# A change to a kernel

A Trainium2 kernel in Tile for eight cores. Each change is traced through the code before it is run; then its result is given, and at the end why.

## The inputs

From the reference program:

~~~python
D_MODEL = 1024
BATCH = 1
SEQ = 1024
DEPTH = 1
CHUNK = 64
BLOCK_Q = 128
SB_HEADS = 8
SB_HEAD_DIM = 64
SB_WIDTH = SB_HEADS * SB_HEAD_DIM
DIFF_HEADS = 4
DIFF_HEAD_DIM = 64
DIFF_WIDTH = DIFF_HEADS * 2 * DIFF_HEAD_DIM
REL_BUCKETS = 32
REL_MAX_DIST = 128
D_FF = 4 * D_MODEL
N_BRANCHES = 2
IN_COLS = 3 * SB_WIDTH + 3 * DIFF_WIDTH + N_BRANCHES * D_MODEL
NORM_EPS = 1e-6
kernel_name = "hybrid_stickbreak_diffattn_block"
_drawn_inputs = setup_float32
def setup_float32(seed: int = 0) -> dict:
    key = jax.random.key(0)
    ks = jax.random.split(key, 20)
    f32 = jnp.float32
    def w(k, shape, fan_in):
        return jax.random.normal(k, shape, f32) * (fan_in ** -0.5)
    def gain(k, shape):
        return 1.0 + 0.02 * jax.random.normal(k, shape, f32)
    return {
        "x": jax.random.normal(ks[0], (BATCH, SEQ, D_MODEL), f32),
        "w_in": w(ks[1], (DEPTH, D_MODEL, IN_COLS), D_MODEL),
        "w_sb_out": w(ks[2], (DEPTH, SB_WIDTH, D_MODEL), SB_WIDTH),
        "w_diff_out": w(ks[3], (DEPTH, DIFF_WIDTH, D_MODEL), DIFF_WIDTH),
        "w_o": w(ks[4], (DEPTH, D_MODEL, D_MODEL), D_MODEL),
        "lambda_q1": 0.1 * jax.random.normal(ks[5], (DEPTH, DIFF_HEAD_DIM), f32),
        "lambda_k1": 0.1 * jax.random.normal(ks[6], (DEPTH, DIFF_HEAD_DIM), f32),
        "lambda_q2": 0.1 * jax.random.normal(ks[7], (DEPTH, DIFF_HEAD_DIM), f32),
        "lambda_k2": 0.1 * jax.random.normal(ks[8], (DEPTH, DIFF_HEAD_DIM), f32),
        "w_subln": gain(ks[9], (DEPTH, 2 * DIFF_HEAD_DIM)),
        "rel_bias": 0.5 * jax.random.normal(ks[10], (REL_BUCKETS, DIFF_HEADS), f32),
        "g_pre_mix": gain(ks[11], (DEPTH, D_MODEL)),
        "g_post_mix": gain(ks[12], (DEPTH, D_MODEL)),
        "g_pre_mlp": gain(ks[13], (DEPTH, D_MODEL)),
        "g_post_mlp": gain(ks[14], (DEPTH, D_MODEL)),
        "w_up": w(ks[15], (DEPTH, D_MODEL, D_FF), D_MODEL),
        "w_down": w(ks[16], (DEPTH, D_FF, D_MODEL), D_FF),
    }
def setup_float32(seed=0):
    import zlib
    import numpy as np
    out = dict(_drawn_inputs(seed))
    spreads = {}
    factors = {'lambda_q1': 64.0,
     'w_subln': 4.401,
     'g_post_mix': 10.551,
     'g_pre_mlp': 12.679,
     'g_post_mlp': 18.233}
    for name, (base, spread) in spreads.items():
        noise = np.random.default_rng([zlib.crc32(name.encode()), seed]).standard_normal(out[name].shape)
        drawn = base * np.exp(spread * noise) if base else spread * noise
        out[name] = __import__('jax').numpy.asarray(drawn.astype(out[name].dtype))
    for name, factor in factors.items():
        out[name] = (out[name] * factor).astype(out[name].dtype)
    return out
def setup_inputs():
    return {k: jnp.asarray(v).astype(jnp.bfloat16) for k, v in setup_float32(0).items()}
~~~

## The kernel

This version passes the check below.

~~~python
import contextlib
import concourse.bass as bass
import concourse.tile as tile
from concourse import mybir
from concourse.libnrt import PhysicalAddress
from concourse.replica_groups import get_dma_mask_from_physical, logical_to_physical_core_id
F32 = mybir.dt.float32
BF = mybir.dt.bfloat16
AF = mybir.ActivationFunctionType
OP = mybir.AluOpType
AX = mybir.AxisListType
POOL = mybir.EngineType.Pool
ALL = [list(range(8))]
EPS = 1e-6
STARTS = [0, 1, 2, 3, 4, 5, 6, 7, 8, 12, 16, 23, 32, 46, 64, 91]
def input_shard_spec():
    return {
        "x": (None, ("core_a", "core_b", "hbm"), None),
        "rel_bias": (None, ("core_a", "core_b")),
        "w_up": (None, None, "hbm"),
        "w_down": (None, "hbm", None),
    }
def route(arm, rank):
    phys = logical_to_physical_core_id(int(arm.logical) - int(arm.logical) % 8 + rank)
    pa = PhysicalAddress.from_phys(phys)
    mask = get_dma_mask_from_physical(arm.pa.phys, phys)
    return dict(pid=pa.pnc, routing_id=pa.rid, dma_engine_mask=mask), bin(mask).count("1")
def kernel(tc, ins, outs):
    nc = tc.nc
    out = outs[0]
    x = ins["x"]
    w_in = ins["w_in"]
    pe, act, dve, pool = nc.tensor, nc.scalar, nc.vector, nc.gpsimd
    act.preload_act_table_set("natural_log_exp_and_others")
    st = contextlib.ExitStack()
    with st:
        cst = st.enter_context(tc.sbuf_pool(name="cst", bufs=1))
        sm = st.enter_context(tc.sbuf_pool(name="sm", bufs=2))
        early = contextlib.ExitStack()
        wk = early.enter_context(tc.sbuf_pool(name="wk", bufs=2))
        ps = st.enter_context(tc.psum_pool(name="ps", bufs=1))
        dram = st.enter_context(tc.tile_pool(name="dram", bufs=1, space=bass.MemoryType.DRAM))
        def bank(shape, dt, name):
            return ps.tile(shape, dt, name=name, tag="bank", bufs=7)
        ident = cst.tile([128, 128], BF, name="ident")
        pool.memset(ident[:], 1.0)
        pool.affine_select(ident[:], ident[:], pattern=[[1, 128]], compare_op=OP.is_equal, fill=0.0, base=0, channel_multiplier=-1)
        identf = cst.tile([128, 128], F32, name="identf")
        onesf = cst.tile([128, 128], F32, name="onesf")
        dve.memset(onesf[:], 1.0)
        epsc = cst.tile([128, 1], F32, name="epsc")
        dve.memset(epsc[:], EPS)
        xown = cst.tile([128, 1024], BF, name="xown")
        nc.sync.dma_start(out=xown[:], in_=x[0, :, :])
        gcol = cst.tile([17, 128], BF, name="gcol")
        nc.sync.dma_start(out=gcol[0:8, :], in_=ins["g_pre_mix"][0, :].rearrange("(k p) -> k p", p=128))
        nc.sync.dma_start(out=gcol[8:16, :], in_=ins["g_pre_mlp"][0, :].rearrange("(k p) -> k p", p=128))
        nc.sync.dma_start(out=gcol[16:17, :], in_=ins["w_subln"][0:1, :])
        pid = nc.partition_id()
        wA = cst.tile([128, 8, 128], BF, name="wA")
        wB = cst.tile([128, 8, 128], BF, name="wB")
        wV = cst.tile([128, 8, 128], BF, name="wV")
        def wcols(off, n):
            return w_in[0, :, bass.ds(off, n)].rearrange("(k p) n -> p k n", p=128)
        nc.sync.dma_start(out=wA[:, :, 0:64], in_=wcols(pid * 64, 64))
        nc.sync.dma_start(out=wA[:, :, 64:128], in_=wcols(pid * 64 + 1536, 64))
        nc.sync.dma_start(out=wB[:, :, 0:64], in_=wcols(pid * 64 + 512, 64))
        nc.sync.dma_start(out=wB[:, :, 64:128], in_=wcols(pid * 64 + 2048, 64))
        tab0 = cst.tile([1, 32], BF, name="tab0")
        nc.sync.dma_start(out=tab0[:], in_=ins["rel_bias"][:, 0:1].rearrange("b o -> o b"))
        wsb = cst.tile([128, 4, 1024], BF, name="wsb")
        wG = cst.tile([128, 8, 2048], BF, name="wG", tag="wG")
        wdf = cst.tile([128, 4, 1024], BF, name="wdf")
        wo = cst.tile([128, 8, 1024], BF, name="wo")
        wup = cst.tile([128, 8, 2048], BF, name="wup")
        gpostB = cst.tile([128, 1024], BF, name="gpostB")
        gpmB = cst.tile([128, 1024], BF, name="gpmB")
        lams = []
        for n in ("lambda_q1", "lambda_k1", "lambda_q2", "lambda_k2"):
            lt = cst.tile([128, 64], BF, name="l_" + n)
            lams.append((lt, ins[n][0:1, :].to_broadcast([128, 64])))
        queue = []
        paced = []
        def sync_dep(a, b):
            tc.add_manual_dep(a.ins, b.ins.name, mybir.DependencyInfo(mybir.DependencyClass.Sync, mybir.DependencyReason.DATA), reason="pace")
        def pload(dst, src, first=None):
            d = nc.sync.dma_start(out=dst, in_=src)
            if first is not None:
                sync_dep(d, first)
            if paced:
                tc.add_manual_dep(d.ins, paced[-1].ins.name, mybir.DependencyInfo(mybir.DependencyClass.NoSync, mybir.DependencyReason.DATA), reason="order")
            if len(paced) >= 3:
                sync_dep(d, paced[-3])
            paced.append(d)
            return d
        def load_rest(first):
            pload(wV[:, :, 0:64], wcols(pid * 64 + 1024, 64), first)
            pload(wV[:, :, 64:128], wcols(pid * 64 + 2560, 64))
            for k in range(8):
                pload(wG[:, k, :], w_in[0, 128 * k:128 * k + 128, 3072:5120])
            for k in range(2):
                pload(wsb[:, 2 * k:2 * k + 2, :], ins["w_sb_out"][0, 256 * k:256 * k + 256, :].rearrange("(k p) n -> p k n", p=128))
            for lt, src in lams:
                pload(lt[:], src)
            for k in range(2):
                pload(wdf[:, 2 * k:2 * k + 2, :], ins["w_diff_out"][0, 256 * k:256 * k + 256, :].rearrange("(k p) n -> p k n", p=128))
            for k in range(4):
                pload(wo[:, 2 * k:2 * k + 2, :], ins["w_o"][0, 256 * k:256 * k + 256, :].rearrange("(k p) n -> p k n", p=128))
            pload(gpostB[:], ins["g_post_mix"][0:1, :].to_broadcast([128, 1024]))
            for k in range(2):
                pload(wup[:, k, :], ins["w_up"][0, 128 * k:128 * k + 128, :])
        ntri = cst.tile([128, 128], BF, name="ntri")
        pool.memset(ntri[:], -1.0)
        pool.affine_select(ntri[:], ntri[:], pattern=[[-1, 128]], compare_op=OP.is_ge, fill=0.0, base=0, channel_multiplier=1)
        nones = cst.tile([128, 128], BF, name="nones")
        pool.memset(nones[:], -1.0)
        cap = cst.tile([128, 128], BF, name="cap")
        pool.memset(cap[:], 3.0e38)
        pool.affine_select(cap[:], cap[:], pattern=[[1, 128]], compare_op=OP.is_gt, fill=0.0, base=0, channel_multiplier=-1)
        hTs = [cst.tile([128, 8, 4, 128], BF, name="hT%d" % i, tag="hT%d" % i) for i in range(2)]
        zb = cst.tile([128, 512], BF, name="zb")
        dve.memset(zb[:], 0.0)
        def warm(n):
            wb = bank([128, 512], F32, "wb")
            for _ in range(n):
                pe.matmul(wb[:], lhsT=zb[:, 0:128], rhs=zb[:], start=True, stop=True)
        qTs = cst.tile([128, 1024], BF, name="qTs")
        qTd = cst.tile([128, 1024], BF, name="qTd")
        dve.memset(qTs[64:128, :], 0.0)
        dve.memset(qTd[0:64, :], 0.0)
        kT = cst.tile([128, 1024], BF, name="kT")
        V = cst.tile([128, 3, 8, 64], BF, name="V")
        lcum = cst.tile([128, 1024], BF, name="lcum")
        dve.memset(lcum[:], 0.0)
        yps = ps.tile([128, 8, 64], F32, name="yps", tag="acc", bufs=1)
        def rms_rstd(ss, scale, name, bias=None, w=1):
            r = sm.tile([128, w], F32, name=name)
            act.activation(r[:], ss, AF.Ln, scale=scale, bias=epsc[:] if bias is None else bias)
            act.activation(r[:], r[:], AF.Exp, scale=-0.5)
            return r
        PEe, ACTe, DVEe = (mybir.EngineType.PE, mybir.EngineType.Activation, mybir.EngineType.DVE)
        order = contextlib.ExitStack()
        order.enter_context(tc.manual_schedule(engines={PEe, ACTe, DVEe}))
        dve.tensor_copy(identf[:], ident[:])
        ss = sm.tile([128, 1], F32, name="ss")
        warm(5)
        junk = wk.tile([128, 1024], BF, name="P", bufs=3)
        act.activation(junk[:], xown[:], AF.Square, accum_out=ss[:])
        r = rms_rstd(ss[:], 1.0 / 1024, "rstd")
        pt = [bank([128, n, 128], BF, "pt") for n in (4, 4)]
        gps = bank([128, 32], BF, "gps")
        for k in range(8):
            pe.transpose(pt[k // 4][:, k % 4, :], xown[:, 128 * k:128 * k + 128], ident[:])
            if k == 2:
                pe.transpose(gps[:, 0:17], gcol[:], ident[0:17, 0:17])
        gT = cst.tile([128, 17], BF, name="gT")
        dve.tensor_copy(gT[:], gps[:, 0:17])
        gTf = cst.tile([128, 16], F32, name="gTf")
        dve.tensor_copy(gTf[:], gps[:, 0:16])
        subw = cst.tile([128, 1], F32, name="subw")
        xg = cst.tile([128, 8, 128], BF, name="xg")
        dve.tensor_tensor(xg[:, 0:4, :], pt[0][:], gT[:, 0:4].unsqueeze(2).to_broadcast([128, 4, 128]), OP.mult)
        for k in range(4, 8):
            act.activation(xg[:, k, :], pt[1][:, k - 4, :], AF.Copy, scale=gTf[:, k:k + 1])
        rall = cst.tile([128, 8, 132], F32, name="rall")
        pay = cst.tile([128, 132], F32, name="pay")
        dve.memset(pay[:, 128:132], 0.0)
        hown = cst.tile([128, 8, 128], BF, name="hown")
        with tc.collective(replica_groups=ALL, shared_outs=[hTs[0][:], hTs[1][:], rall[:]], sems=3, stream="h") as cc:
            incs = []
            for i in range(2):
                incs.append(cc.remote_dma_broadcast_einops(hTs[i][:].rearrange("p r k c -> p r (k c)"), xg[:, 4 * i:4 * i + 4, :].rearrange("p k c -> p (k c)"), remote_sem=cc.sems[i], repeat="R p f -> S p R f"))
            sem2 = cc.sems[2]
            dg = cst.tile([128, 128], F32, name="dg")
            dve.tensor_scalar(dg[:], identf[:], r[:], None, OP.mult)
            prs = bank([128, 128], F32, "prs")
            pe.matmul(prs[:], lhsT=onesf[:], rhs=dg[:], start=True, stop=True)
            warm(14)
            dve.tensor_copy(pay[:, 0:128], prs[:])
            dve.tensor_copy(pay[:, 128:129], r[:])
            inc2 = cc.remote_dma_broadcast_einops(rall[:], pay[:], remote_sem=sem2, repeat="R p f -> S p R f")
            dve.tensor_tensor(hown[:], xg[:], pay[:, 0:128].unsqueeze(1).to_broadcast([128, 8, 128]), OP.mult)
            dve.tensor_scalar(subw[:], gT[:, 16:17], 0.8, None, OP.mult)
            tab = cst.tile([1, 32], F32, name="tab")
            tabf = cst.tile([1, 32], F32, name="tabf")
            dve.tensor_copy(tabf[:], tab0[:])
            dve.tensor_scalar(tab[:], tabf[:], tabf[0:1, 15:16], None, OP.subtract)
            gvec = cst.tile([1, 384], BF, name="gvec")
            dve.memset(gvec[:], 0.0)
            for b in range(16):
                lo = STARTS[b]
                hi = STARTS[b + 1] - 1 if b < 15 else 255
                if b < 15:
                    dve.tensor_copy(gvec[0:1, 255 - hi:255 - lo + 1], tab[0:1, b:b + 1].to_broadcast([1, hi - lo + 1]))
                lo2, hi2 = max(lo, 1), min(hi, 63)
                if hi2 >= lo2:
                    dve.tensor_copy(gvec[0:1, 255 + lo2:255 + hi2 + 1], tab[0:1, 16 + b:17 + b].to_broadcast([1, hi2 - lo2 + 1]))
            gd = dram.tile([1, 384], BF, name="gd")
            nc.gpsimd.dma_start(out=gd[:], in_=gvec[:])
            brev = cst.tile([128, 256], BF, name="brev")
            gap = gd[:]
            nc.gpsimd.dma_start(out=brev[:], in_=bass.AP(gap.tensor, gap.offset, [[1, 128], [1, 256]]))
            pool.memset(brev[64:128, 192:256], -1.0e30)
            jrev = cst.tile([128, 128], BF, name="jrev")
            pool.memset(jrev[:], 1.0)
            pool.affine_select(jrev[:], jrev[:], pattern=[[1, 128]], compare_op=OP.is_equal, fill=0.0, base=-127, channel_multiplier=1)
            for i in range(2):
                cc.wait_inc(cc.sems[i], incs[i], acquire=[hTs[i][:]])
            cc.wait_inc(sem2, inc2, acquire=[rall[:]])
        last = {}
        PRI = {
            ('qk', 0): 0.18, ('v', 0): 0.34, ('g', 0): 0.97, ('qk', 1): 0.16, ('v', 1): 0.09, ('g', 1): 1.2,
            ('qk', 2): 0.16, ('v', 2): 0.09, ('g', 2): 1.04, ('qk', 3): 0.16, ('v', 3): 0.31, ('g', 3): 1.91,
            ('df', 0): 0.64, ('sb', 0, 0): 0.26, ('sb', 0, 1): 0.52, ('df', 1): 0.62, ('sb', 1, 0): -0.24, ('sb', 1, 1): 0.14,
            ('df', 2): 0.71, ('sb', 2, 0): 0.07, ('sb', 2, 1): 0.34, ('df', 3): 0.63, ('sb', 3, 0): 0.04, ('sb', 3, 1): 0.02,
            ('df', 4): 0.19, ('sb', 4, 0): 2.66, ('sb', 4, 1): 0.04, ('df', 5): 0.29, ('sb', 5, 0): -0.29, ('sb', 5, 1): 0.01,
            ('df', 6): 0.28, ('sb', 6, 0): 0.93, ('sb', 6, 1): 0.04, ('df', 7): 0.3, ('sb', 7, 0): 1.79, ('sb', 7, 1): -0.01,
            'lam': 1.26, 'so': 0.86, 'vx': 2.82, 'm': 0.38, 'lc': -0.0,
        }
        ALLOW = {"bank": 7, "sb": 6, "df": 3}
        FREE = {"pe": 0.0, "act": 0.0, "dve": 0.0}
        slots = {r: [0.0] * n for r, n in ALLOW.items()}
        done = {}
        units = []
        last = {}
        def op(eng, cost, need=(), alloc=None, free=None, sets=(), lat=0.25):
            return dict(eng=eng, cost=cost, need=need, alloc=alloc or {}, free=free or {}, sets=sets, lat=lat)
        def add(name, gen, t=0.0):
            units.append([PRI.get(name, 0.0), gen, next(gen), t])
        def run_units():
            while units:
                best = None
                for u in units:
                    o = u[2]
                    if any(k not in done for k in o["need"]) or any(len(slots[r]) < n for r, n in o["alloc"].items()):
                        continue
                    t = max([u[3], FREE.get(o["eng"], 0.0)] + [done[k] for k in o["need"]])
                    for r, n in o["alloc"].items():
                        t = max(t, sorted(slots[r])[n - 1])
                    key = t + u[0]
                    if best is None or key < best[0]:
                        best = (key, t, u)
                assert best is not None, [u[2] for u in units]
                _, t, u = best
                o = u[2]
                for r, n in o["alloc"].items():
                    slots[r] = sorted(slots[r])[n:]
                end = t + o["cost"]
                if o["eng"] in FREE:
                    FREE[o["eng"]] = end
                for r, n in o["free"].items():
                    slots[r] += [end + 0.2] * n
                for k in o["sets"]:
                    done[k] = end + o["lat"]
                try:
                    u[2] = next(u[1])
                    u[3] = end + (0.08 if u[2]["eng"] == o["eng"] else o["lat"])
                except StopIteration:
                    units.remove(u)
        PC = 0.0005
        def AC(n):
            return 0.07 + 0.00083 * n
        def DC(n):
            return 0.08 + 0.00104 * n
        def u_qk(p):
            c0 = 256 * p
            for i in range(4):
                half = i // 2
                yield op("pe", 1024 * PC, alloc={"bank": 1} if i == 0 else None, need=[("h", half)])
                if i == 0:
                    pab = bank([128, 512], F32, "pab")
                wt, cc0 = (wB, 256) if i % 2 else (wA, 0)
                for k in range(4):
                    last.setdefault("pe", pe.matmul(pab[:, cc0:cc0 + 256], lhsT=wt[:, 4 * half + k, :], rhs=hTs[half][:, 2 * p:2 * p + 2, k, :], start=(i == 0 and k == 0), stop=(half == 1 and k == 3), skip_group_check=True))
            pq = pab[:, 0:256].rearrange("p (t c) -> p t c", t=2)
            pk = pab[:, 256:512].rearrange("p (t c) -> p t c", t=2)
            rs = rall[:, 2 * p:2 * p + 2, 0:128]
            def v2(tile_, lo):
                return tile_[lo:lo + 64, c0:c0 + 256].rearrange("p (t c) -> p t c", t=2)
            yield op("dve", DC(256), sets=[("q", 2 * p), ("q", 2 * p + 1)])
            dve.scalar_tensor_tensor(v2(qTs, 0), pq[0:64], 0.125, rs[0:64], OP.mult, OP.mult)
            yield op("dve", DC(256), sets=[("k", 2 * p), ("k", 2 * p + 1)])
            dve.tensor_tensor(kT[:, c0:c0 + 256].rearrange("p (t c) -> p t c", t=2), pk, rs, OP.mult)
            yield op("dve", DC(256), sets=[("qd", 2 * p), ("qd", 2 * p + 1)], free={"bank": 1})
            dve.scalar_tensor_tensor(v2(qTd, 64), pq[64:128], 0.125, rs[64:128], OP.mult, OP.mult)
        def u_v(p):
            for i in range(4):
                half, u = i // 2, i % 2
                yield op("pe", 512 * PC, alloc={"bank": 1} if i == 0 else None, need=[("wV",), ("h", half)])
                if i == 0:
                    pv = bank([128, 2, 128], F32, "pv")
                for k in range(4):
                    pe.matmul(pv[:, u, :], lhsT=hTs[half][:, 2 * p + u, k, :], rhs=wV[:, 4 * half + k, :], start=(i == 0 and k == 0), stop=(half == 1 and k == 3), skip_group_check=True)
            for u in range(2):
                t = 2 * p + u
                yield op("act", AC(128), sets=[("v", t)], free={"bank": 1} if u else None)
                act.activation(V[:, 0:2, t, :], pv[:, u, :].rearrange("p (a d) -> p a d", a=2), AF.Copy, scale=rall[:, t, 128:129])
        def u_vx():
            yield op("none", 4.0, need=[("v", t) for t in range(8)], sets=[("vd",)])
            with tc.collective(replica_groups=ALL, shared_outs=[V[:, 2]], sems=1, stream="v") as cc:
                (sem,) = cc.sems
                for arm in tc.SwitchCoreId([POOL], n=128):
                    to, n = route(arm, (int(arm.logical) % 8) ^ 1)
                    cc.remote_dma(V[:, 2], V[:, 1], remote_sem=sem, **to)
                cc.wait_inc(sem, 16, acquire=[V[:, 2]])
        def u_lcum(j, c, L, lo, hi):
            n = hi - lo
            need = [("o1", j, c)] + ([("lc", j + 1, c)] if j < 4 * c + 3 else [])
            yield op("dve", 0.07 + 0.00055 * n, need=need, sets=[("lc", j, c)])
            dve.tensor_tensor(lcum[:, lo:hi], lcum[:, lo:hi], L[:, :n], OP.add)
        def u_stick(j, c):
            lo, hi = max(128 * j, 512 * c), 512 * c + 512
            n = hi - lo
            qn = [("q", t) for t in range(lo // 128, hi // 128)]
            yield op("pe", n * PC, need=[("k", j)] + qn, alloc={"bank": 1, "sb": 1})
            z = bank([128, 512], F32, "z")
            pe.matmul(z[:, :n], lhsT=kT[:, 128 * j:128 * j + 128], rhs=qTs[:, lo:hi], start=True, stop=True)
            yield op("act", AC(n))
            e = wk.tile([128, 512], F32, name="e", bufs=6)
            act.activation(e[:, :n], z[:, :n], AF.Exp)
            yield op("act", AC(n), sets=[("ln", j, c)])
            last["ln"] = act.activation(e[:, :n], e[:, :n], AF.Ln, bias=1.0)
            yield op("dve", DC(n))
            L = wk.tile([128, 512], BF, name="L", bufs=6)
            dve.scalar_tensor_tensor(L[:, :n], z[:, :n], 20.0, e[:, :n], OP.max, OP.min)
            diag = lo == 128 * j
            if diag:
                yield op("dve", 0.14)
                dve.tensor_tensor(L[:, 0:128], L[:, 0:128], cap[:], OP.min)
            yield op("pe", n * PC)
            pe.matmul(z[:, :n], lhsT=ntri[:], rhs=L[:, :n], start=False, stop=True, skip_group_check=True)
            if j < 4 * c + 3:
                yield op("pe", n * PC, need=[("lc", j + 1, c)], sets=[("o1", j, c)])
                pe.matmul(z[:, :n], lhsT=nones[:], rhs=lcum[:, lo:hi], start=False, stop=True, skip_group_check=True)
            else:
                done[("o1", j, c)] = 0.0
            if j > 0:
                add("lc", u_lcum(j, c, L, lo, hi), FREE["pe"])
            yield op("act", AC(n), free={"bank": 1})
            w = wk.tile([128, 512], BF, name="w", bufs=6)
            act.activation(w[:, :n], z[:, :n], AF.Exp)
            if diag:
                yield op("dve", 0.14)
                dve.tensor_tensor(w[:, 0:128], w[:, 0:128], cap[:], OP.min)
            first = (j, c) == (7, 1)
            yield op("pe", n // 128 * 64 * PC, need=[("v", j)] + ([] if first else [("pv", 7, 1)]), sets=[("pv", j, c)], free={"sb": 1})
            for a in range(n // 128):
                t = lo // 128 + a
                pe.matmul(yps[:, t, :], lhsT=w[:, 128 * a:128 * a + 128], rhs=V[:, 0, j, :], start=first, stop=(j == 0), skip_group_check=True)
        dsend = cst.tile([128, 8, 128], BF, name="dsend")
        def u_diff(t):
            nk = 128 * (t + 1)
            cks = [(a, min(a + 512, nk)) for a in range(0, nk, 512)]
            nc_ = len(cks)
            ss_ = []
            for i, (a, b) in enumerate(cks):
                yield op("pe", (b - a + 128) * PC, need=[("qd", t), ("bias",)] + [("k", j) for j in range(a // 128, b // 128)] + ([("s", t + 1)] if t < 7 else []), alloc={"bank": 1, "df": 1} if i == 0 else {"bank": 1}, sets=[("s", t)] if i == nc_ - 1 else [])
                s_ = bank([128, 512], F32, "s_")
                ss_.append(s_)
                pe.matmul(s_[:, :b - a], lhsT=qTd[:, 128 * t:128 * t + 128], rhs=kT[:, a:b], start=True, stop=True)
                for o in range(2):
                    kt = t - 1 + o
                    if a <= 128 * kt < b:
                        pe.matmul(s_[:, 128 * kt - a:128 * kt - a + 128], lhsT=jrev[:], rhs=brev[:, 128 * o:128 * o + 128], start=False, stop=True, skip_group_check=True)
            nm = sm.tile([128, 2], F32, name="nm", bufs=4)
            for i, (a, b) in enumerate(cks):
                yield op("dve", DC(b - a))
                dve.tensor_reduce(nm[:, i:i + 1], ss_[i][:, :b - a], AX.X, OP.max, negate=True)
            if nc_ == 2:
                yield op("dve", 0.1)
                dve.tensor_tensor(nm[:, 0:1], nm[:, 0:1], nm[:, 1:2], OP.min)
            P = wk.tile([128, 1024], BF, name="P", bufs=3)
            l = sm.tile([128, 2], F32, name="l", bufs=4)
            for i, (a, b) in enumerate(cks):
                yield op("act", AC(b - a) + 0.1, free={"bank": 1})
                act.activation(P[:, a:b], ss_[i][:, :b - a], AF.Exp, bias=nm[:, 0:1], accum_out=l[:, i:i + 1])
            yield op("pe", nk * PC, alloc={"bank": 1})
            tp = bank([128, 8, 128], BF, "tp")
            for j in range(t + 1):
                pe.transpose(tp[:, j, :], P[:, 128 * j:128 * j + 128], ident[:])
            h = (t + 2) // 2
            PT = wk.tile([128, 8, 128], BF, name="PT", bufs=3)
            yield op("dve", DC(128 * (t + 1)), free={"bank": 1})
            dve.tensor_copy(PT[:, 0:t + 1, :], tp[:, 0:t + 1, :])
            yield op("pe", nk * PC, need=[("vd",)], alloc={"bank": 1})
            o_ = bank([128, 128], F32, "o_")
            for j in range(t + 1):
                pe.matmul(o_[:], lhsT=PT[:, j, :], rhs=V[:, 1:3, j, :], start=(j == 0), stop=(j == t))
            yield op("dve", 0.5, free={"bank": 1, "df": 1}, sets=[("d", t)])
            rl = sm.tile([128, 1], F32, name="rl", bufs=4)
            if nc_ == 2:
                dve.tensor_tensor(l[:, 0:1], l[:, 0:1], l[:, 1:2], OP.add)
            dve.reciprocal(rl[:], l[:, 0:1])
            dve.tensor_scalar(dsend[:, t, :], o_[:], rl[:], None, OP.mult)
        sg = cst.tile([128, 16, 128], BF, name="sg")
        def u_gate(g):
            for m in range(4):
                yield op("pe", 1024 * PC, need=[("wG",)], alloc={"bank": 1} if m == 0 else None)
                if m == 0:
                    pg = bank([128, 4, 128], F32, "pg")
                c = 128 * (4 * g + m)
                for k in range(8):
                    pe.matmul(pg[:, m, :], lhsT=wG[:, k, c:c + 128], rhs=hown[:, k, :], start=(k == 0), stop=(k == 7))
            eg = wk.tile([128, 512], F32, name="e", bufs=6)[:].rearrange("p (m c) -> p m c", m=4)
            yield op("act", AC(512), free={"bank": 1})
            act.activation(eg, pg[:], AF.Exp, scale=-1.0)
            yield op("act", AC(512))
            act.activation(eg, eg, AF.Ln, bias=1.0)
            yield op("act", AC(512), sets=[("g", g)])
            act.activation(sg[:, 4 * g:4 * g + 4, :], eg, AF.Exp, scale=-1.0)
        ysend = cst.tile([128, 8, 64], BF, name="ysend")
        yrecv = cst.tile([128, 8, 64], BF, name="yrecv")
        yT = cst.tile([128, 4, 128], BF, name="yT")
        t1 = cst.tile([128, 8, 128], BF, name="t1")
        def u_sbout():
            yield op("dve", DC(512), need=[("pv", 0, 0), ("pv", 0, 1)])
            dve.tensor_copy(ysend[:], yps[:])
            with tc.collective(replica_groups=ALL, shared_outs=[yrecv[:]], sems=1, stream="a") as cc:
                (sem,) = cc.sems
                inc = cc.remote_dma_broadcast_einops(yrecv[:], ysend[:], remote_sem=sem, rearrange="R p S f -> S p R f")
                cc.wait_inc(sem, inc, acquire=[yrecv[:]])
            yield op("none", 5.0)
            yield op("pe", 512 * PC, alloc={"bank": 1})
            tpy = bank([128, 4, 128], BF, "tpy")
            yr = yrecv[:].rearrange("p (a b) f -> p a (b f)", b=2)
            for a in range(4):
                pe.transpose(tpy[:, a, :], yr[:, a, :], ident[:])
            yield op("dve", DC(512), free={"bank": 1})
            dve.tensor_copy(yT[:], tpy[:])
            for hh in range(2):
                yield op("pe", 2048 * PC, need=[("g", hh)], alloc={"bank": 1})
                psb = bank([128, 4, 128], F32, "psb")
                for nt in range(4):
                    for k in range(4):
                        c = 128 * (4 * hh + nt)
                        pe.matmul(psb[:, nt, :], lhsT=wsb[:, k, c:c + 128], rhs=yT[:, k, :], start=(k == 0), stop=(k == 3))
                yield op("dve", DC(512), free={"bank": 1}, sets=[("t1", hh)])
                sl = slice(4 * hh, 4 * hh + 4)
                dve.tensor_tensor(t1[:, sl, :], sg[:, sl, :], psb[:], OP.mult)
        neglam = cst.tile([128, 1], F32, name="neglam")
        mT = cst.tile([128, 8, 128], BF, name="mT")
        drecv = cst.tile([128, 8, 128], BF, name="drecv")
        def u_dx():
            yield op("none", 0.0, need=[("d", t) for t in range(8)])
            with tc.collective(replica_groups=ALL, shared_outs=[drecv[:]], sems=1, stream="a") as cc:
                (sem,) = cc.sems
                inc = cc.remote_dma_broadcast_einops(drecv[:], dsend[:], remote_sem=sem, rearrange="R p S f -> S p R f")
                cc.wait_inc(sem, inc, acquire=[drecv[:]])
            yield op("none", 2.7)
            dr = drecv[:].rearrange("p (h b) f -> p h b f", b=2)
            yd = wk.tile([128, 512], F32, name="e", bufs=6)[:].rearrange("p (h c) -> p h c", h=4)
            for o in range(2):
                yield op("dve", 0.42)
                ydi = dve.scalar_tensor_tensor(yd[:, :, 64 * o:64 * o + 64], dr[:, :, 1, 64 - 64 * o:128 - 64 * o], neglam[:], dr[:, :, 0, 64 * o:64 * o + 64], OP.mult, OP.add)
            load_down(ydi)
            ydq = wk.tile([128, 512], F32, name="e", bufs=6)[:].rearrange("p (h c) -> p h c", h=4)
            dss = wk.tile([128, 4], F32, name="dss", bufs=1)
            yield op("dve", 0.7, sets=[("dss",)])
            dve.tensor_tensor(ydq[:, 2:4, :], yd[:, 2:4, :], yd[:, 2:4, :], OP.mult)
            dve.tensor_reduce(dss[:, 2:4], ydq[:, 2:4, :], AX.X, OP.add)
            yield op("act", 0.9)
            for h in range(2):
                act.activation(ydq[:, h, :], yd[:, h, :], AF.Square, accum_out=dss[:, h:h + 1])
            drs = rms_rstd(dss[:], 1.0 / 128, "drs", w=4)
            ydn = wk.tile([128, 4, 128], BF, name="ydn", bufs=1)
            yield op("act", 0.4)
            for h in range(2):
                act.activation(ydn[:, h, :], yd[:, h, :], AF.Copy, scale=drs[:, h:h + 1])
            yield op("dve", 0.3)
            dve.tensor_tensor(ydn[:, 2:4, :], yd[:, 2:4, :], drs[:, 2:4].unsqueeze(2).to_broadcast([128, 2, 128]), OP.mult)
            ydT = wk.tile([128, 4, 128], BF, name="ydT", bufs=1)
            tpd = []
            for h in range(2):
                yield op("pe", 0.13, alloc={"bank": 1})
                tpd.append(bank([128, 2, 128], BF, "tpd"))
                for a in range(2):
                    pe.transpose(tpd[h][:, a, :], ydn[:, 2 * h + a, :], ident[:])
            yield op("act", 0.3, free={"bank": 1})
            act.activation(ydT[:, 0:2, :], tpd[0][:], AF.Copy, scale=subw[:])
            yield op("dve", 0.3, free={"bank": 1})
            dve.tensor_scalar(ydT[:, 2:4, :], tpd[1][:], subw[:], None, OP.mult)
            for q_ in range(4):
                yield op("pe", 1024 * PC, alloc={"bank": 1})
                pdf = bank([128, 2, 128], F32, "pdf")
                for nn in range(2):
                    nt = 2 * q_ + nn
                    for k in range(4):
                        pe.matmul(pdf[:, nn, :], lhsT=wdf[:, k, 128 * nt:128 * nt + 128], rhs=ydT[:, k, :], start=(k == 0), stop=(k == 3))
                add("m", u_merge(q_, pdf), FREE["pe"] + 0.2)
        def u_merge(q_, pdf):
            sl = slice(2 * q_, 2 * q_ + 2)
            yield op("dve", 0.55, need=[("t1", q_ // 2), ("g", 2 + q_ // 2)], free={"bank": 1})
            dve.tensor_tensor(mT[:, sl, :], sg[:, 8 + 2 * q_:10 + 2 * q_, :], pdf[:], OP.mult)
            dve.tensor_tensor(mT[:, sl, :], mT[:, sl, :], t1[:, sl, :], OP.add)
        def u_lam():
            lsum = wk.tile([128, 2], F32, name="lsum", bufs=1)
            lj = wk.tile([128, 64], F32, name="lj", bufs=1)
            for i in range(2):
                yield op("dve", 0.3, need=[("lamw",)])
                dve.tensor_tensor(lj[:], lams[2 * i][0][:], lams[2 * i + 1][0][:], OP.mult)
                dve.tensor_reduce(lsum[:, i:i + 1], lj[:], AX.X, OP.add)
            lexp = wk.tile([128, 2], F32, name="lexp", bufs=1)
            yield op("act", 0.1)
            act.activation(lexp[:], lsum[:], AF.Exp)
            yield op("dve", 0.2)
            dve.tensor_tensor(neglam[:], lexp[:, 1:2], lexp[:, 0:1], OP.subtract)
            dve.tensor_scalar(neglam[:], neglam[:], 0.2, None, OP.subtract)
        wdn = cst.tile([128, 16, 1024], BF, name="wdn", tag="wG")
        def load_down(first):
            for k in range(2, 8):
                pload(wup[:, k, :], ins["w_up"][0, 128 * k:128 * k + 128, :], first if k == 2 else None)
            pload(gpmB[:], ins["g_post_mlp"][0:1, :].to_broadcast([128, 1024]))
            for k in range(8):
                pload(wdn[:, 2 * k:2 * k + 2, :], ins["w_down"][0, 256 * k:256 * k + 256, :].rearrange("(k p) n -> p k n", p=128))
        def u_load():
            yield op("none", 0.0, need=[("q", 7)])
            load_rest(last["pe"])
        sticks = [(7, 1), (6, 1), (5, 1), (4, 1), (3, 1), (3, 0), (2, 1), (2, 0), (1, 1), (1, 0), (0, 1), (0, 0)]
        done[("h", 0)] = 0.0
        done[("h", 1)] = 3.0
        done[("bias",)] = 8.0
        done[("wG",)] = 20.0
        done[("wV",)] = 6.5
        add("vx", u_vx())
        add("ld", u_load())
        for i, p in enumerate((3, 2, 1, 0)):
            add(("qk", p), u_qk(p))
            add(("v", p), u_v(p))
        for j, c in sticks:
            add(("sb", j, c), u_stick(j, c))
        for i, t in enumerate(range(7, -1, -1)):
            add(("df", t), u_diff(t))
        add("so", u_sbout())
        add("dx", u_dx())
        done[("lamw",)] = 35.0
        add("lam", u_lam())
        for g in range(4):
            add(("g", g), u_gate(g))
        run_units()
        order.close()
        early.close()
        late = st.enter_context(tc.sbuf_pool(name="late", bufs=1, reuse_waits="tile"))
        po = [bank([128, 512], F32, "po") for _ in range(2)]
        for c, ks in ((0, range(4)), (1, range(4)), (0, range(4, 8)), (1, range(4, 8))):
            for k in ks:
                pe.matmul(po[c][:], lhsT=mT[:, k, :], rhs=wo[:, k, 512 * c:512 * c + 512], start=(k == 0), stop=(k == 7))
        ss1 = late.tile([128, 2], F32, name="ss1")
        junk1 = late.tile([128, 1024], BF, name="junk1")
        pg1 = late.tile([128, 1024], BF, name="pg1")
        for c in range(2):
            sl = slice(512 * c, 512 * c + 512)
            act.activation(junk1[:, sl], po[c][:], AF.Square, accum_out=ss1[:, c:c + 1])
            dve.tensor_tensor(pg1[:, sl], po[c][:], gpostB[:, sl], OP.mult)
        b1 = late.tile([128, 1], F32, name="b1")
        dve.tensor_scalar(b1[:], ss1[:, 0:1], 1.0 / 1024, EPS, OP.mult, OP.add)
        r1 = rms_rstd(ss1[:, 1:2], 1.0 / 1024, "r1", bias=b1[:])
        dr1 = late.tile([128, 128], BF, name="dr1")
        dve.tensor_scalar(dr1[:], ident[:], r1[:], None, OP.mult)
        x2T = late.tile([128, 8, 128], BF, name="x2T")
        cuts = ((0, 2), (2, 5), (5, 8))
        tpx = [bank([128, b - a, 128], F32, "tpx") for a, b in cuts]
        for (a, b), tp_ in zip(cuts, tpx):
            for k in range(a, b):
                pe.matmul(tp_[:, k - a, :], lhsT=xown[:, 128 * k:128 * k + 128], rhs=ident[:], start=(k == a), stop=False, skip_group_check=True)
        for (a, b), tp_ in zip(cuts, tpx):
            for k in range(a, b):
                pe.matmul(tp_[:, k - a, :], lhsT=pg1[:, 128 * k:128 * k + 128], rhs=dr1[:], start=False, stop=True, skip_group_check=True)
            if a == 0:
                for k in range(a, b):
                    act.activation(x2T[:, k, :], tp_[:, k - a, :], AF.Copy, scale=gTf[:, 8 + k:9 + k])
            else:
                dve.tensor_tensor(x2T[:, a:b, :], tp_[:], gT[:, 8 + a:8 + b].unsqueeze(2).to_broadcast([128, b - a, 128]), OP.mult)
        x2 = late.tile([128, 1024], BF, name="x2")
        for c in range(2):
            sl = slice(512 * c, 512 * c + 512)
            dve.scalar_tensor_tensor(x2[:, sl], pg1[:, sl], r1[:], xown[:, sl], OP.mult, OP.add)
        xpT = late.tile([128, 8, 128], BF, name="xpT")
        with tc.collective(replica_groups=ALL, shared_outs=[xpT[:]], sems=1, stream="x") as cc:
            (sem,) = cc.sems
            for arm in tc.SwitchCoreId([POOL], n=128):
                to, n = route(arm, (int(arm.logical) % 8) ^ 1)
                cc.remote_dma(xpT[:], x2T[:], remote_sem=sem, **to)
            cc.wait_inc(sem, 16, acquire=[xpT[:]])
        ss2 = late.tile([128, 1], F32, name="ss2")
        act.activation(junk1[:], x2[:], AF.Square, accum_out=ss2[:])
        r2 = rms_rstd(ss2[:], 1.0 / 1024, "r2")
        r2s = late.tile([128, 1], F32, name="r2s")
        dve.tensor_tensor(r2s[:], r2[:], r2[:], OP.mult)
        r24 = late.tile([128, 1], F32, name="r24")
        dve.tensor_scalar(r24[:], r2s[:], r2s[:], 1.0 / 1024, OP.mult, OP.mult)
        uT = late.tile([128, 2, 16, 128], BF, name="uT")
        def up(slot, src):
            for g in range(4):
                pu = bank([128, 4, 128], F32, "pu")
                for m in range(4):
                    c = 128 * (4 * g + m)
                    for k in range(8):
                        pe.matmul(pu[:, m, :], lhsT=wup[:, k, c:c + 128], rhs=src[:, k, :], start=(k == 0), stop=(k == 7))
                rl_ = late.tile([128, 4, 128], BF, name="rl_", bufs=2)
                act.activation(rl_[:], pu[:], AF.Relu)
                dve.tensor_tensor(uT[:, slot, 4 * g:4 * g + 4, :], rl_[:], rl_[:], OP.mult)
        up(0, x2T)
        up(1, xpT)
        def down(slot, name):
            pd = [bank([128, 512], F32, name) for _ in range(2)]
            for c in range(2):
                for k in range(16):
                    pe.matmul(pd[c][:], lhsT=uT[:, slot, k, :], rhs=wdn[:, k, 512 * c:512 * c + 512], start=(k == 0), stop=(k == 15))
            return pd
        pdp = down(1, "pdp")
        part = late.tile([128, 1024], BF, name="part")
        for c in range(2):
            sl = slice(512 * c, 512 * c + 512)
            act.activation(part[:, sl], pdp[c][:], AF.Copy)
        prv = late.tile([128, 1024], BF, name="prv")
        with tc.collective(replica_groups=ALL, shared_outs=[prv[:]], sems=1, stream="p") as cc:
            (sem,) = cc.sems
            for arm in tc.SwitchCoreId([POOL], n=128):
                to, n = route(arm, (int(arm.logical) % 8) ^ 1)
                cc.remote_dma(prv[:], part[:], remote_sem=sem, **to)
            cc.wait_inc(sem, 16, acquire=[prv[:]])
        mg = late.tile([128, 1024], F32, name="mg")
        ss3 = late.tile([128, 3], F32, name="ss3")
        b3 = late.tile([128, 1], F32, name="b3")
        for i, (a, b) in enumerate(((0, 512), (512, 768), (768, 1024))):
            pdo = bank([128, 512], F32, "pdo")
            n = b - a
            for k in range(16):
                pe.matmul(pdo[:, :n], lhsT=uT[:, 0, k, :], rhs=wdn[:, k, a:b], start=(k == 0), stop=(k == 15))
                if k == 12:
                    pe.matmul(pdo[:, :n], lhsT=ident[:], rhs=prv[:, a:b], start=False, stop=False)
            act.activation(junk1[:, a:b], pdo[:, :n], AF.Square, accum_out=ss3[:, i:i + 1])
            dve.scalar_tensor_tensor(mg[:, a:b], pdo[:, :n], r2s[:], gpmB[:, a:b], OP.mult, OP.mult)
            if i == 1:
                dve.tensor_tensor(b3[:], ss3[:, 0:1], ss3[:, 1:2], OP.add)
                dve.tensor_scalar(b3[:], b3[:], r24[:], EPS, OP.mult, OP.add)
        r3 = rms_rstd(ss3[:, 2:3], r24[:], "r3", bias=b3[:])
        fins = []
        for c in range(2):
            sl = slice(512 * c, 512 * c + 512)
            fin = late.tile([128, 512], BF, name="fin%d" % c)
            dve.scalar_tensor_tensor(fin[:], mg[:, sl], r3[:], x2[:, sl], OP.mult, OP.add)
            fins.append(fin)
        falls = [cst.tile([128, 4, 2, 512], BF, name="fall%d" % c, tag="hT%d" % c) for c in range(2)]
        parts = [falls[c][:, i] for c in range(2) for i in range(4)]
        with tc.collective(replica_groups=ALL, shared_outs=parts, sems=8, stream="g") as cc:
            sems = cc.sems
            for arm in tc.SwitchCoreId([POOL], n=128):
                r = int(arm.logical) % 8
                if r:
                    to, n = route(arm, 0)
                    for c in range(2):
                        cc.remote_dma(falls[c][:, r // 2, r % 2, :], fins[c][:], remote_sem=sems[4 * c + r // 2], **to)
                else:
                    cc.wait_entry_barrier(synchronizes=parts)
                    base = int(arm.logical)
                    me = arm.pa.phys
                    for c in range(2):
                        for i in range(4):
                            tot = 0
                            for q in (2 * i, 2 * i + 1):
                                if q:
                                    src = logical_to_physical_core_id(base + q)
                                    tot += bin(get_dma_mask_from_physical(src, me)).count("1")
                            cc.wait_inc(sems[4 * c + i], tot, acquire=[parts[4 * c + i]])
        with tc.If(pid == 0):
            for c in range(2):
                sl = slice(512 * c, 512 * c + 512)
                nc.sync.dma_start(out=out[0, 0:128, sl], in_=fins[c][:])
                nc.scalar.dma_start(out=out[0, 128:256, sl], in_=falls[c][:, 0, 1, :])
                for i in range(1, 4):
                    eng = nc.sync if i % 2 else nc.scalar
                    eng.dma_start(out=out[0, 256 * i:256 * i + 256, sl].rearrange("(r p) f -> p r f", p=128), in_=falls[c][:, i])
~~~

## The check

Each version is built for the chip and then run in the instruction-level simulator with its race detector on. The run must end, and the outputs must be finite and agree with the reference within bounds. A version can fail by a data race, a semaphore race, a deadlock, NaN or inf, wrong values, a read of memory that it has not written, or a refusal by the build. The simulator fills memory that was never written with NaN and refuses most reads of bytes that still belong to an earlier tile. Tile gives a tile its slot at its first write; tiles of one tag take their slots in the order in which the code first writes them, while other ready work may be reordered; a deadlock over slots is found when the kernel is built.

## Change 1, to the kernel above

~~~diff
--- before.py
+++ after.py
@@ -209,13 +209,13 @@
             cc.wait_inc(sem2, inc2, acquire=[rall[:]])
         last = {}
         PRI = {
-            ('qk', 0): 0.18, ('v', 0): 0.34, ('g', 0): 0.97, ('qk', 1): 0.16, ('v', 1): 0.09, ('g', 1): 1.2,
-            ('qk', 2): 0.16, ('v', 2): 0.09, ('g', 2): 1.04, ('qk', 3): 0.16, ('v', 3): 0.31, ('g', 3): 1.91,
-            ('df', 0): 0.64, ('sb', 0, 0): 0.26, ('sb', 0, 1): 0.52, ('df', 1): 0.62, ('sb', 1, 0): -0.24, ('sb', 1, 1): 0.14,
-            ('df', 2): 0.71, ('sb', 2, 0): 0.07, ('sb', 2, 1): 0.34, ('df', 3): 0.63, ('sb', 3, 0): 0.04, ('sb', 3, 1): 0.02,
-            ('df', 4): 0.19, ('sb', 4, 0): 2.66, ('sb', 4, 1): 0.04, ('df', 5): 0.29, ('sb', 5, 0): -0.29, ('sb', 5, 1): 0.01,
-            ('df', 6): 0.28, ('sb', 6, 0): 0.93, ('sb', 6, 1): 0.04, ('df', 7): 0.3, ('sb', 7, 0): 1.79, ('sb', 7, 1): -0.01,
-            'lam': 1.26, 'so': 0.86, 'vx': 2.82, 'm': 0.38, 'lc': -0.0,
+            ('qk', 0): 0.14, ('v', 0): 0.23, ('g', 0): 1.06, ('qk', 1): 0.08, ('v', 1): 0.15, ('g', 1): 0.79,
+            ('qk', 2): 0.02, ('v', 2): 0.23, ('g', 2): 1.29, ('qk', 3): -0.01, ('v', 3): 0.07, ('g', 3): 1.78,
+            ('df', 0): 0.63, ('sb', 0, 0): 0.66, ('sb', 0, 1): 0.61, ('df', 1): 0.76, ('sb', 1, 0): 0.07, ('sb', 1, 1): 0.52,
+            ('df', 2): 0.63, ('sb', 2, 0): -0.06, ('sb', 2, 1): 0.52, ('df', 3): 0.63, ('sb', 3, 0): 0.03, ('sb', 3, 1): 0.07,
+            ('df', 4): 0.4, ('sb', 4, 0): 1.54, ('sb', 4, 1): 0.13, ('df', 5): 0.45, ('sb', 5, 0): 2.8, ('sb', 5, 1): -0.11,
+            ('df', 6): 0.39, ('sb', 6, 0): 1.32, ('sb', 6, 1): 0.04, ('df', 7): 0.14, ('sb', 7, 0): 2.11, ('sb', 7, 1): -0.0,
+            'lam': 1.55, 'so': 1.13, 'vx': 1.12, 'm': 2.25, 'lc': -0.01,
         }
         ALLOW = {"bank": 7, "sb": 6, "df": 3}
         FREE = {"pe": 0.0, "act": 0.0, "dve": 0.0}
@@ -380,7 +380,7 @@
                 pe.transpose(tp[:, j, :], P[:, 128 * j:128 * j + 128], ident[:])
             h = (t + 2) // 2
             PT = wk.tile([128, 8, 128], BF, name="PT", bufs=3)
-            yield op("dve", DC(128 * (t + 1)), free={"bank": 1})
+            yield op("dve", 0.08 + 0.07 * (t + 1), free={"bank": 1})
             dve.tensor_copy(PT[:, 0:t + 1, :], tp[:, 0:t + 1, :])
             yield op("pe", nk * PC, need=[("vd",)], alloc={"bank": 1})
             o_ = bank([128, 128], F32, "o_")
@@ -425,7 +425,7 @@
             yr = yrecv[:].rearrange("p (a b) f -> p a (b f)", b=2)
             for a in range(4):
                 pe.transpose(tpy[:, a, :], yr[:, a, :], ident[:])
-            yield op("dve", DC(512), free={"bank": 1})
+            yield op("dve", 0.34, free={"bank": 1})
             dve.tensor_copy(yT[:], tpy[:])
             for hh in range(2):
                 yield op("pe", 2048 * PC, need=[("g", hh)], alloc={"bank": 1})
@@ -463,11 +463,10 @@
                 act.activation(ydq[:, h, :], yd[:, h, :], AF.Square, accum_out=dss[:, h:h + 1])
             drs = rms_rstd(dss[:], 1.0 / 128, "drs", w=4)
             ydn = wk.tile([128, 4, 128], BF, name="ydn", bufs=1)
-            yield op("act", 0.4)
-            for h in range(2):
-                act.activation(ydn[:, h, :], yd[:, h, :], AF.Copy, scale=drs[:, h:h + 1])
-            yield op("dve", 0.3)
-            dve.tensor_tensor(ydn[:, 2:4, :], yd[:, 2:4, :], drs[:, 2:4].unsqueeze(2).to_broadcast([128, 2, 128]), OP.mult)
+            yield op("dve", 0.48, sets=[("ydn",)])
+            dve.tensor_tensor(ydn[:, 1:4, :], yd[:, 1:4, :], drs[:, 1:4].unsqueeze(2).to_broadcast([128, 3, 128]), OP.mult)
+            yield op("act", 0.2)
+            act.activation(ydn[:, 0, :], yd[:, 0, :], AF.Copy, scale=drs[:, 0:1])
             ydT = wk.tile([128, 4, 128], BF, name="ydT", bufs=1)
             tpd = []
             for h in range(2):
@@ -540,20 +539,23 @@
         order.close()
         early.close()
         late = st.enter_context(tc.sbuf_pool(name="late", bufs=1, reuse_waits="tile"))
-        po = [bank([128, 512], F32, "po") for _ in range(2)]
-        for c, ks in ((0, range(4)), (1, range(4)), (0, range(4, 8)), (1, range(4, 8))):
+        pieces = ((0, 512), (512, 768), (768, 1024))
+        po = [bank([128, b - a], F32, "po") for a, b in pieces]
+        for i, ks in ((0, range(4)), (1, range(4)), (2, range(4)), (0, range(4, 8)), (1, range(4, 8)), (2, range(4, 8))):
+            a, b = pieces[i]
             for k in ks:
-                pe.matmul(po[c][:], lhsT=mT[:, k, :], rhs=wo[:, k, 512 * c:512 * c + 512], start=(k == 0), stop=(k == 7))
-        ss1 = late.tile([128, 2], F32, name="ss1")
+                pe.matmul(po[i][:], lhsT=mT[:, k, :], rhs=wo[:, k, a:b], start=(k == 0), stop=(k == 7))
+        ss1 = late.tile([128, 3], F32, name="ss1")
         junk1 = late.tile([128, 1024], BF, name="junk1")
         pg1 = late.tile([128, 1024], BF, name="pg1")
-        for c in range(2):
-            sl = slice(512 * c, 512 * c + 512)
-            act.activation(junk1[:, sl], po[c][:], AF.Square, accum_out=ss1[:, c:c + 1])
-            dve.tensor_tensor(pg1[:, sl], po[c][:], gpostB[:, sl], OP.mult)
         b1 = late.tile([128, 1], F32, name="b1")
-        dve.tensor_scalar(b1[:], ss1[:, 0:1], 1.0 / 1024, EPS, OP.mult, OP.add)
-        r1 = rms_rstd(ss1[:, 1:2], 1.0 / 1024, "r1", bias=b1[:])
+        for i, (a, b) in enumerate(pieces):
+            act.activation(junk1[:, a:b], po[i][:], AF.Square, accum_out=ss1[:, i:i + 1])
+            dve.tensor_tensor(pg1[:, a:b], po[i][:], gpostB[:, a:b], OP.mult)
+            if i == 1:
+                dve.tensor_tensor(b1[:], ss1[:, 0:1], ss1[:, 1:2], OP.add)
+                dve.tensor_scalar(b1[:], b1[:], 1.0 / 1024, EPS, OP.mult, OP.add)
+        r1 = rms_rstd(ss1[:, 2:3], 1.0 / 1024, "r1", bias=b1[:])
         dr1 = late.tile([128, 128], BF, name="dr1")
         dve.tensor_scalar(dr1[:], ident[:], r1[:], None, OP.mult)
         x2T = late.tile([128, 8, 128], BF, name="x2T")
@@ -665,8 +667,9 @@
                             cc.wait_inc(sems[4 * c + i], tot, acquire=[parts[4 * c + i]])
         with tc.If(pid == 0):
             for c in range(2):
+                nc.sync.dma_start(out=out[0, 0:128, 512 * c:512 * c + 512], in_=fins[c][:])
+            for c in range(2):
                 sl = slice(512 * c, 512 * c + 512)
-                nc.sync.dma_start(out=out[0, 0:128, sl], in_=fins[c][:])
                 nc.scalar.dma_start(out=out[0, 128:256, sl], in_=falls[c][:, 0, 1, :])
                 for i in range(1, 4):
                     eng = nc.sync if i % 2 else nc.scalar
~~~

### Trace

1. The hunks in order.
- `PRI`: new numbers for most unit names. It changes the order in which `run_units` emits PE, ACT and DVE code, so it touches tags `bank`, `e`, `L`, `w`, `P` and `PT`.
- `u_diff`, `PT` copy: only the modelled cost changes, to `0.08 + 0.07 * (t + 1)`.
- `u_sbout`, `yT` copy: modelled cost 0.34.
- `u_dx`: DVE now writes `ydn[:, 1:4, :]` and ACT writes only `ydn[:, 0, :]`; new key `("ydn",)`.
- Late part: `po` becomes three tiles of 512, 256 and 256 columns; `ss1` becomes `[128, 3]`; `b1` is formed inside the loop.
- Output: both `fins` stores come first on the sync queue.

2. Can the new order deadlock over PSUM slots? `bank` has 7 buffers, and `yps` with tag `acc` takes the eighth bank. A unit is eligible only if `len(slots[r]) < n` is false, and `slots[r] += [end + 0.2] * n` happens when the freeing op is chosen. The instructions after that op's yield are emitted by `next(u[1])` in the same pass. So the last reader of a bank stands in the code before the next bank's first write, for any `PRI`. This holds for `z` (freed at the `w` Exp), `s_` (at the `P` Exp), `tp`, `o_`, `pg` and `pdf`. No numbers in `PRI` can break it.

3. Can the loop strand itself at `assert best is not None`? Stick `(j, c)` waits for `("lc", j + 1, c)` while holding a bank and one of six `sb` places.
- For c=1, 7 and 6 need only qk 3; 5 and 4 need qk 2; 3 and 2 need qk 1. Six places would have to fill with sticks whose head has not begun.
- With the new values, (2,0) at -0.06 may start before (3,0) at 0.03. Both become ready from qk 1, so (3,0) follows within hundredths.
- (5,1) at -0.11 becomes ready a qk pass after 7 and 6.
- (2,1), (1,1) and (0,1) sit at 0.52 to 0.61, behind their heads.

No filling of six places without a head appears. Four held `pdf` banks leave three for `psb` and `pg`, so `'m': 2.25` only delays.

4. SBUF tags.
- `w` lives from the Exp to the `yps` matmul, where `sb` is freed: at most six for six buffers.
- `P` and `PT` live inside `df`, three places for three buffers.
- `L` can outlive `sb` through `u_lcum`. But `("o1", j, c)` needs the preceding `lc`, so one chain lags by about one, and `lc` has -0.01, ahead of almost everything.
- `e` also serves gates, without an `sb` place. A stick's `e` lives through Exp, Ln and the DVE `max/min`, so six live stick tiles at once would likely need DVE to fall far behind ACT. Nothing in the values suggests that.

5. Are there reads whose producers the `need` lists do not order? `V[:, 2]` is covered by `("vd",)`, `sg` by `("g", ...)` and `t1` by `("t1", ...)`. `neglam[:]` is not: the first DVE op of `u_dx` reads it with no `need` on `u_lam`. If `u_lam` were emitted later, the bytes would be unwritten. Its priority moves from 1.26 to 1.55, in the wrong direction.

6. Numbers for that. `lamw` is 35.0. Let D be the modelled end of the last `("d", t)`. `u_dx` passes 0.25, 0.08, 2.7 and 0.25, so its read has key about D + 3.28. If DVE and ACT are free, `u_lam` started at s spends 0.3, 0.08, 0.3, 0.25, 0.1 and 0.25, and its last op has key s + 1.28 + 1.55 = s + 2.83. With s at D the write still wins by 0.45; with s = 35 it needs D above about 34.6.

7. Is D above that? DVE work due before D:
- qk 4.2, `L` 5.8, caps 2.2, lcum 2.7;
- reductions and mins 6.2, `PT` copies 8·0.08 + 36·0.07 = 3.2;
- `dsend` 4.0, `ysend` 0.6.

That is about 28.9. Work starts near 4.3 (half 1 arrives at 3.0, then a pass of about 1.02, then 0.25). DVE idles while qk 2, 1 and 0 trickle out at roughly 5, 6 and 8. This gives at least about 34.5 with perfect packing. The last diff units alternate PE, DVE, ACT, PE, DVE, PE, DVE and leave holes, so D lands nearer 36 or more. `u_lam` is then eligible before D and can use holes or the 3.3 gap.

8. What could still push it? `u_lam`'s ACT op at 1.55 competes with gate ACT ops of 0.49 each at 0.79 to 1.78; two of those in the gap would eat the 0.45. If `u_lam`'s first ops fall before D, the margin is larger. The exact emission order cannot be finished by hand, so this stays a residual risk.

9. The `ydn` split. DVE reads `yd` F32 and `drs[:, 1:4]` widened to `[128, 3, 128]`, and writes `ydn[:, 1:4]`. ACT writes block 0 with scale `drs[:, 0:1]`. All four blocks are written before the transposes `ydn[:, 2 * h + a, :]`. `drs` comes from the earlier ACT code, and Tile places the cross-engine waits. The DVE operands are all in SBUF and start at partition 0. The unused `("ydn",)` key does nothing.

10. `po`. Three tiles pad to a bank each; with three `tpx` that is six of seven. Each piece has its own bank, so `start=(k == 0)` of one piece cannot clear another's bits; the Trainium skill's PSUM page says the clear covers one 2 KiB bank. Trips run k 0..3 for pieces 0, 1, 2, then 4..7, with stop at k=7. `wo[:, k, a:b]` covers 0 to 1024 once.

11. `b1`. At i=1 it becomes (ss0 + ss1)/1024 + EPS, both columns already written by ACT. `r1` takes `ss1[:, 2:3]` at scale 1/1024 plus `b1`: the same mean square. `pg1` is filled over all three pieces. ACT and DVE both read `po[i]`; Tile serializes a same-bank pair of engines.

12. Output stores. Sync issues `fins[0]` and `fins[1]`, then the odd `falls` parts; scalar is unchanged. Destinations are disjoint and every one is still written. Closed.

13. Weighing. Buffers, banks and arithmetic hold on every order. The riskiest access is the `neglam[:]` read in `u_dx`; only the 2.7 delay and the late D keep `dve.tensor_scalar(neglam[:], ...)` ahead of it. The estimate favours the write coming first, so a pass is forecast, with an unwritten read as the leading alternative.

Verdict before the run: it passes the check (chance of passing: 80 in 100).

### Result

The version read memory that it had not written, or went out of bounds.

~~~text
concourse.bass_interp.WorkerFailure: Worker process crashed during simulation: 1 (exit code 1), 4 (exit code 1), 5 (exit code 1), 6 (exit code 1), 7 (exit code 1), 8 (exit code 1)
Worker 1 raised RuntimeError: Attempt to read data for sbuf tensor neglam_293 (id: 60) accessed memory that's uninitialized
(The other workers' errors are in this exception's `raised`, and on stderr.)
~~~

## Trying a fix

Step 5: the message's `neglam_293` is `neglam`, read by `u_dx` before `u_lam` writes it under the new `PRI`. The repair here supplies a key, which holds whatever the priorities. `u_sbout` has the same slip: it names only the two j = 0 sticks before copying `yps`, to which every stick adds.

~~~diff
--- before.py
+++ after.py
@@ -414,5 +414,5 @@
         t1 = cst.tile([128, 8, 128], BF, name="t1")
         def u_sbout():
-            yield op("dve", DC(512), need=[("pv", 0, 0), ("pv", 0, 1)])
+            yield op("dve", DC(512), need=[("pv", j, c) for j, c in sticks])
             dve.tensor_copy(ysend[:], yps[:])
             with tc.collective(replica_groups=ALL, shared_outs=[yrecv[:]], sems=1, stream="a") as cc:
@@ -451,5 +451,5 @@
             yd = wk.tile([128, 512], F32, name="e", bufs=6)[:].rearrange("p (h c) -> p h c", h=4)
             for o in range(2):
-                yield op("dve", 0.42)
+                yield op("dve", 0.42, need=[("neglam",)])
                 ydi = dve.scalar_tensor_tensor(yd[:, :, 64 * o:64 * o + 64], dr[:, :, 1, 64 - 64 * o:128 - 64 * o], neglam[:], dr[:, :, 0, 64 * o:64 * o + 64], OP.mult, OP.add)
             load_down(ydi)
@@ -502,5 +502,5 @@
             yield op("act", 0.1)
             act.activation(lexp[:], lsum[:], AF.Exp)
-            yield op("dve", 0.2)
+            yield op("dve", 0.2, sets=[("neglam",)])
             dve.tensor_tensor(neglam[:], lexp[:, 1:2], lexp[:, 0:1], OP.subtract)
             dve.tensor_scalar(neglam[:], neglam[:], 0.2, None, OP.subtract)
~~~

The key is set as the code writing `neglam` is emitted, and `u_dx` becomes eligible only afterwards. `u_dx` holds no bank or place there, and `u_lam` waits only for the preset `lamw`, so no cycle arises. `sticks` is defined before `u_sbout` starts, and no stick waits for it. Buffer counts stay. The tail order shifts slightly; at most `yd`, `ydq` and four gates share the six `e` buffers. A hidden value or race fault remains the main risk. Chance of passing: 90 in 100.

The patched version passed the check.

The run confirms the `neglam` key, which cures the fault and keeps every hunk; no chip run was made. `u_dx` gives up only an early start. The `yps` hunk was not tested alone. "At most `yd`, `ydq` and four gates share the six `e` buffers" is not shown: sticks use `e`, and `u_dx` does not wait for them. `u_v` reading `wV` on the preset `done[("wV",)] = 6.5`, without a key from `load_rest`, could be mended likewise.

## Why change 1 failed

Tile ties a read to writes traced earlier, not later, and under `manual_schedule` emission order is DVE's execution order. Before the change only the modelled times and the old `PRI` kept the write ahead; nothing enforced it. By the code a chip would be harmed too: DVE would scale the second half by whatever bytes `neglam` held, giving a wrong differential term (not run).

The trace in hindsight. Steps 5 to 7 found the place and then argued it away. Step 6's "With s at D the write still wins by 0.45" assumed DVE and ACT free for `u_lam`, though step 8 itself noted that two gate ACT ops would use up the margin. Step 7's "`u_lam` is then eligible before D and can use holes" ignored that a hole goes to the lowest `t + u[0]`: a `df` op at 0.14 to 0.76 that becomes ready less than about 0.8 later beats 1.55. Its D of "36 or more" was a guess from summed DVE costs, with no order run. Its "DVE work due before D" also counted `L`, caps, lcum and `ysend`, about 11.3 of the 28.9, which no `("d", t)` needs; only modelled times and priorities place them before D, so "at least about 34.5" was no lower bound.

What the print did show: no key from `u_lam`, no `need` on `neglam` in `u_dx`, default priority 0.0 against 1.55, and a hand-set `lamw` of 35.0. An order resting on that is unguarded, and raising `'lam'` weakens it; 80 was too high. Step 8's "cannot be finished by hand" should have lowered the forecast.

Step 3's claim that (2,1), (1,1) and (0,1) sit "at 0.52 to 0.61, behind their heads" was likewise a tendency, not a proof. Step 13's "Buffers, banks and arithmetic hold on every order" claimed more than step 4 had shown, since step 4 rested tags `L` and `e` on these priority values. The trace also listed reads to check in step 5 without `u_sbout`'s copy of `yps`, whose `need` named two sticks; the patched version names them all.

To carry over. When a change retunes priorities of a hand-written emission scheduler, list every tile read whose writer is a different unit and check that a `need` key ties them; where only modelled time separates them, do not count on the margin.
